# Pre-packed modulation weights, constant loads on the Activation queue, and row broadcasts done by TensorE transposes in the norms

A Trainium2 kernel in Tile, reviewed for correctness before it was run.

## The reference

~~~python
import jax
import jax.numpy as jnp
from jax import lax
import numpy as np
D_MODEL = 2048
BATCH = 1
SEQ = 256
DEPTH = 2
GRID_W = 64
CTX_LEN = 256
EPS = 1e-6
NA_HEADS = 16
NA_HEAD_DIM = 128
NA_WIDTH = NA_HEADS * NA_HEAD_DIM
NA_KH = 8
NA_KW = 16
SSD_HEAD_DIM = 64
SSD_WIDTH = D_MODEL
SSD_HEADS = SSD_WIDTH // SSD_HEAD_DIM
SSD_GROUPS = 8
SSD_HPG = SSD_HEADS // SSD_GROUPS
SSD_STATE = 128
SSD_CONV = 5
SSD_CHUNK = 128
SSD_XBC = SSD_WIDTH + 2 * SSD_GROUPS * SSD_STATE
SC_WIDTH = D_MODEL
SC_CONV = 3
MIX_WIDTH = NA_WIDTH + SSD_WIDTH
COL_Q = 0
COL_GATE_A = COL_Q + NA_WIDTH
COL_Z = COL_GATE_A + NA_WIDTH
COL_K = COL_Z + SSD_WIDTH
COL_V = COL_K + NA_WIDTH
COL_XBC = COL_V + NA_WIDTH
COL_DT = COL_XBC + SSD_XBC
EVEN_IN = COL_DT + 2 * SSD_HEADS
ODD_IN = 4 * SC_WIDTH
N_EVEN = (DEPTH + 1) // 2
N_ODD = DEPTH // 2
kernel_name = 'hybrid_natten_ssd_shortconv_dit'
def rms_norm(x, g):
    xf = x.astype(jnp.float32)
    y = xf * lax.rsqrt(jnp.mean(xf * xf, axis=-1, keepdims=True) + EPS)
    return (y * g.astype(jnp.float32)).astype(x.dtype)
def adaln(cond, w, b):
    m = jax.nn.silu(cond) @ w + b
    return jnp.split(m, 3, axis=-1)
def modulate(h, shift, scale):
    return h * (1 + scale) + shift
def cols(p, start, width, base):
    return p[..., start - base:start - base + width]
def heads(t, n, d):
    return t.reshape(*t.shape[:2], n, d)
def dw_conv(x, w, b=None):
    k = w.shape[0]
    y = lax.conv_general_dilated(x, w[:, None, :], window_strides=(1,), padding=[(k // 2, k // 2)],
                                 dimension_numbers=('NWC', 'WIO', 'NWC'), feature_group_count=x.shape[-1])
    return y if b is None else y + b
def neighbourhood_attention(q, k, v, k_ctx, v_ctx, rpb):
    b, seq, nh, dh = q.shape
    rows = seq // GRID_W
    kh = min(NA_KH, rows)
    scale = dh ** -0.5
    qg = q.reshape(b, rows, GRID_W, nh, dh)
    kg = k.reshape(b, rows, GRID_W, nh, dh)
    vg = v.reshape(b, rows, GRID_W, nh, dh)
    col = jnp.arange(GRID_W)
    col_start = jnp.clip(col - NA_KW // 2, 0, GRID_W - NA_KW)
    in_win = (col[None, :] >= col_start[:, None]) & (col[None, :] < col_start[:, None] + NA_KW)
    mask = jnp.broadcast_to(in_win[:, None, :], (GRID_W, kh, GRID_W)).reshape(GRID_W, kh * GRID_W)
    dc_idx = jnp.clip(col[None, :] - col[:, None], -(NA_KW - 1), NA_KW - 1) + NA_KW - 1
    def row_block(r):
        rs = jnp.clip(r - kh // 2, 0, rows - kh)
        qr = lax.dynamic_index_in_dim(qg, r, axis=1, keepdims=False)
        kb = lax.dynamic_slice_in_dim(kg, rs, kh, axis=1).reshape(b, kh * GRID_W, nh, dh)
        vb = lax.dynamic_slice_in_dim(vg, rs, kh, axis=1).reshape(b, kh * GRID_W, nh, dh)
        dr_idx = rs + jnp.arange(kh) - r + NA_KH - 1
        bias = rpb[:, dr_idx[None, :, None], dc_idx[:, None, :]].reshape(nh, GRID_W, kh * GRID_W)
        s_lat = jnp.einsum('bqhd,bkhd->bhqk', qr, kb).astype(jnp.float32) * scale + bias.astype(jnp.float32)
        s_lat = jnp.where(mask, s_lat, -jnp.inf)
        s_ctx = jnp.einsum('bqhd,bkhd->bhqk', qr, k_ctx).astype(jnp.float32) * scale
        pr = jax.nn.softmax(jnp.concatenate([s_lat, s_ctx], axis=-1), axis=-1).astype(v.dtype)
        return (jnp.einsum('bhqk,bkhd->bqhd', pr[..., :kh * GRID_W], vb)
                + jnp.einsum('bhqk,bkhd->bqhd', pr[..., kh * GRID_W:], v_ctx))
    out = lax.map(row_block, jnp.arange(rows))
    return jnp.moveaxis(out, 0, 1).reshape(b, seq, nh, dh)
def context_attention(q, k, v):
    s = jnp.einsum('bqhd,bkhd->bhqk', q, k).astype(jnp.float32) * q.shape[-1] ** -0.5
    pr = jax.nn.softmax(s, axis=-1).astype(v.dtype)
    return jnp.einsum('bhqk,bkhd->bqhd', pr, v)
def ssd_scan(x, dt, a, bm, cm, h0):
    b, seq = x.shape[:2]
    nc = seq // SSD_CHUNK
    def chunks(t):
        return jnp.moveaxis(t.reshape(b, nc, SSD_CHUNK, *t.shape[2:]), 1, 0)
    tri = jnp.tril(jnp.ones((SSD_CHUNK, SSD_CHUNK), bool))[None, :, :, None, None]
    def step(h, inp):
        xc, dtc, bc, cc = inp
        cs = jnp.cumsum(dtc * a, axis=1)
        seg = cs[:, :, None] - cs[:, None, :]
        decay = jnp.exp(jnp.where(tri, seg, -jnp.inf))
        cb = jnp.einsum('bign,bjgn->bijg', cc, bc)
        w = cb[..., None] * decay * dtc[:, None]
        y = jnp.einsum('bijgr,bjgrp->bigrp', w, xc)
        y = y + jnp.einsum('bign,bgrpn->bigrp', cc, h) * jnp.exp(cs)[..., None]
        to_end = jnp.exp(cs[:, -1:] - cs) * dtc
        h = h * jnp.exp(cs[:, -1])[..., None, None] + jnp.einsum('bjgn,bjgr,bjgrp->bgrpn', bc, to_end, xc)
        return h, y
    h, ys = lax.scan(step, h0, (chunks(x), chunks(dt), chunks(bm), chunks(cm)))
    return jnp.moveaxis(ys, 0, 1).reshape(x.shape), h
def ssd_final_state(x, dt, a, bm):
    cs = jnp.cumsum(dt * a, axis=1)
    to_end = jnp.exp(cs[:, -1:] - cs) * dt
    return jnp.einsum('bjgn,bjgr,bjgrp->bgrpn', bm, to_end, x)
def _flip(t, rev):
    return jnp.flip(t, axis=1) if rev else t
def bidirectional_ssd(lat, con, a, want_ctx):
    xs, dt, bm, cm = lat
    xs_c, dt_c, bm_c, cm_c = con
    b = xs.shape[0]
    y = jnp.zeros_like(xs)
    yc = jnp.zeros_like(xs_c) if want_ctx else None
    for d in range(2):
        rev = d == 1
        if want_ctx:
            h0 = jnp.zeros((b, SSD_GROUPS, SSD_HPG, SSD_HEAD_DIM, SSD_STATE), jnp.float32)
            yc_d, hc = ssd_scan(_flip(xs_c, rev), _flip(dt_c[:, :, d], rev), a[d], _flip(bm_c, rev), _flip(cm_c, rev), h0)
            yc = yc + _flip(yc_d, rev)
        else:
            hc = ssd_final_state(_flip(xs_c, rev), _flip(dt_c[:, :, d], rev), a[d], _flip(bm_c, rev))
        y_d, _ = ssd_scan(_flip(xs, rev), _flip(dt[:, :, d], rev), a[d], _flip(bm, rev), _flip(cm, rev), hc)
        y = y + _flip(y_d, rev)
    return y, yc
def ssd_inputs(p, base, conv_w, conv_b, dt_bias):
    b, seq = p.shape[:2]
    gn = SSD_GROUPS * SSD_STATE
    xbc = jax.nn.silu(dw_conv(cols(p, COL_XBC, SSD_XBC, base), conv_w, conv_b)).astype(jnp.float32)
    xs = xbc[..., :SSD_WIDTH].reshape(b, seq, SSD_GROUPS, SSD_HPG, SSD_HEAD_DIM)
    bm = xbc[..., SSD_WIDTH:SSD_WIDTH + gn].reshape(b, seq, SSD_GROUPS, SSD_STATE)
    cm = xbc[..., SSD_WIDTH + gn:].reshape(b, seq, SSD_GROUPS, SSD_STATE)
    dt_raw = cols(p, COL_DT, 2 * SSD_HEADS, base).astype(jnp.float32).reshape(b, seq, 2, SSD_GROUPS, SSD_HPG)
    dt = jax.nn.softplus(dt_raw + dt_bias.astype(jnp.float32).reshape(2, SSD_GROUPS, SSD_HPG))
    return xs, dt, bm, cm
def gated_group_rmsnorm(y, z, g):
    b, seq = y.shape[:2]
    yz = (y.reshape(b, seq, SSD_WIDTH) * jax.nn.silu(z.astype(jnp.float32))).reshape(b, seq, SSD_GROUPS, -1)
    yz = yz * lax.rsqrt(jnp.mean(yz * yz, axis=-1, keepdims=True) + EPS)
    return (yz.reshape(b, seq, SSD_WIDTH) * g.astype(jnp.float32)).astype(z.dtype)
def na_ssd_mixer(h, hc, w_in, conv_w, conv_b, a_log, dt_bias, d_skip, ssm_norm_g,
                 q_norm_g, k_norm_g, rpb, w_out, update_ctx):
    b, seq, _ = h.shape
    p = h @ w_in
    base = 0 if update_ctx else COL_K
    pc = hc @ w_in[:, base:]
    q = rms_norm(heads(cols(p, COL_Q, NA_WIDTH, 0), NA_HEADS, NA_HEAD_DIM), q_norm_g)
    k = rms_norm(heads(cols(p, COL_K, NA_WIDTH, 0), NA_HEADS, NA_HEAD_DIM), k_norm_g)
    v = heads(cols(p, COL_V, NA_WIDTH, 0), NA_HEADS, NA_HEAD_DIM)
    kc = rms_norm(heads(cols(pc, COL_K, NA_WIDTH, base), NA_HEADS, NA_HEAD_DIM), k_norm_g)
    vc = heads(cols(pc, COL_V, NA_WIDTH, base), NA_HEADS, NA_HEAD_DIM)
    ya = neighbourhood_attention(q, k, v, kc, vc, rpb).reshape(b, seq, NA_WIDTH)
    ya = ya * jax.nn.silu(cols(p, COL_GATE_A, NA_WIDTH, 0))
    a = -jnp.exp(a_log.astype(jnp.float32)).reshape(2, SSD_GROUPS, SSD_HPG)
    d = d_skip.astype(jnp.float32).reshape(SSD_GROUPS, SSD_HPG)[..., None]
    lat = ssd_inputs(p, 0, conv_w, conv_b, dt_bias)
    con = ssd_inputs(pc, base, conv_w, conv_b, dt_bias)
    y_ssd, yc_ssd = bidirectional_ssd(lat, con, a, update_ctx)
    yb = gated_group_rmsnorm(y_ssd + d * lat[0], cols(p, COL_Z, SSD_WIDTH, 0), ssm_norm_g)
    out = jnp.concatenate([ya, yb], axis=-1) @ w_out
    out_c = None
    if update_ctx:
        n_ctx = hc.shape[1]
        qc = rms_norm(heads(cols(pc, COL_Q, NA_WIDTH, 0), NA_HEADS, NA_HEAD_DIM), q_norm_g)
        yac = context_attention(qc, kc, vc).reshape(b, n_ctx, NA_WIDTH) * jax.nn.silu(cols(pc, COL_GATE_A, NA_WIDTH, 0))
        ybc = gated_group_rmsnorm(yc_ssd + d * con[0], cols(pc, COL_Z, SSD_WIDTH, 0), ssm_norm_g)
        out_c = jnp.concatenate([yac, ybc], axis=-1) @ w_out
    return out, out_c
def short_conv_mixer(h, w_in, conv_w, w_out):
    p = h @ w_in
    bg, cg, hv, g = jnp.split(p, 4, axis=-1)
    y = bg * dw_conv(cg * hv, conv_w)
    return (jax.nn.silu(g) * y) @ w_out
def setup_inputs(seed: int = 0) -> dict:
    key = jax.random.key(seed)
    ks = jax.random.split(key, 21)
    nrm = jax.random.normal
    dt0 = jnp.exp(jax.random.uniform(ks[11], (N_EVEN, 2, SSD_HEADS), minval=float(np.log(1e-3)), maxval=float(np.log(1e-1))))
    return {
        'x': nrm(ks[0], (BATCH, SEQ, D_MODEL), jnp.float32),
        'c': nrm(ks[1], (BATCH, D_MODEL), jnp.float32),
        'ctx': nrm(ks[2], (BATCH, CTX_LEN, D_MODEL), jnp.float32),
        'c_ctx': nrm(ks[3], (D_MODEL,), jnp.float32),
        'ada_w': nrm(ks[4], (DEPTH, D_MODEL, 3 * D_MODEL), jnp.float32) * (0.5 * D_MODEL ** -0.5),
        'ada_b': nrm(ks[5], (DEPTH, 3 * D_MODEL), jnp.float32) * 0.02,
        'norm_g': 1.0 + 0.05 * nrm(ks[6], (DEPTH, D_MODEL), jnp.float32),
        'na_ssd_w_in': nrm(ks[7], (N_EVEN, D_MODEL, EVEN_IN), jnp.float32) * D_MODEL ** -0.5,
        'ssd_conv_w': nrm(ks[8], (N_EVEN, SSD_CONV, SSD_XBC), jnp.float32) * SSD_CONV ** -0.5,
        'ssd_conv_b': nrm(ks[9], (N_EVEN, SSD_XBC), jnp.float32) * 0.02,
        'ssd_a_log': jnp.log(jax.random.uniform(ks[10], (N_EVEN, 2, SSD_HEADS), minval=1.0, maxval=16.0)),
        'ssd_dt_bias': dt0 + jnp.log(-jnp.expm1(-dt0)),
        'ssd_d': 1.0 + 0.1 * nrm(ks[12], (N_EVEN, SSD_HEADS), jnp.float32),
        'ssd_norm_g': 1.0 + 0.05 * nrm(ks[13], (N_EVEN, SSD_WIDTH), jnp.float32),
        'q_norm_g': 1.0 + 0.05 * nrm(ks[14], (N_EVEN, NA_HEAD_DIM), jnp.float32),
        'k_norm_g': 1.0 + 0.05 * nrm(ks[15], (N_EVEN, NA_HEAD_DIM), jnp.float32),
        'na_rpb': nrm(ks[16], (N_EVEN, NA_HEADS, 2 * NA_KH - 1, 2 * NA_KW - 1), jnp.float32) * 0.1,
        'na_ssd_w_out': nrm(ks[17], (N_EVEN, MIX_WIDTH, D_MODEL), jnp.float32) * MIX_WIDTH ** -0.5,
        'sc_w_in': nrm(ks[18], (N_ODD, D_MODEL, ODD_IN), jnp.float32) * D_MODEL ** -0.5,
        'sc_conv_w': nrm(ks[19], (N_ODD, SC_CONV, SC_WIDTH), jnp.float32) * SC_CONV ** -0.5,
        'sc_w_out': nrm(ks[20], (N_ODD, SC_WIDTH, D_MODEL), jnp.float32) * SC_WIDTH ** -0.5,
    }
def reference(x, c, ctx, c_ctx, ada_w, ada_b, norm_g, na_ssd_w_in, ssd_conv_w, ssd_conv_b,
              ssd_a_log, ssd_dt_bias, ssd_d, ssd_norm_g, q_norm_g, k_norm_g, na_rpb,
              na_ssd_w_out, sc_w_in, sc_conv_w, sc_w_out):
    for i in range(DEPTH):
        update_ctx = any(j % 2 == 0 for j in range(i + 1, DEPTH))
        needs_ctx = (i % 2 == 0) or update_ctx
        shift, scale, gate = adaln(c, ada_w[i], ada_b[i])
        h = modulate(rms_norm(x, norm_g[i]), shift[:, None], scale[:, None])
        if needs_ctx:
            shift_c, scale_c, gate_c = adaln(c_ctx, ada_w[i], ada_b[i])
            hc = modulate(rms_norm(ctx, norm_g[i]), shift_c, scale_c)
        if i % 2 == 0:
            e = i // 2
            y, yc = na_ssd_mixer(h, hc, na_ssd_w_in[e], ssd_conv_w[e], ssd_conv_b[e], ssd_a_log[e],
                                 ssd_dt_bias[e], ssd_d[e], ssd_norm_g[e], q_norm_g[e], k_norm_g[e],
                                 na_rpb[e], na_ssd_w_out[e], update_ctx)
        else:
            o = i // 2
            y = short_conv_mixer(h, sc_w_in[o], sc_conv_w[o], sc_w_out[o])
            yc = short_conv_mixer(hc, sc_w_in[o], sc_conv_w[o], sc_w_out[o]) if update_ctx else None
        x = x + gate[:, None] * y
        if update_ctx:
            ctx = ctx + gate_c * yc
    return x
_drawn_inputs = setup_inputs
def setup_inputs(seed=0):
    import zlib
    import numpy as np
    out = dict(_drawn_inputs(seed))
    spreads = {}
    factors = {'ctx': 3.036,
     'ssd_conv_b': 8.0,
     'ssd_d': 7.602,
     'ssd_norm_g': 4.706,
     'q_norm_g': 8.0,
     'k_norm_g': 8.0,
     'na_rpb': 64.0}
    for name, (base, spread) in spreads.items():
        noise = np.random.default_rng([zlib.crc32(name.encode()), seed]).standard_normal(out[name].shape)
        drawn = base * np.exp(spread * noise) if base else spread * noise
        out[name] = jnp.asarray(drawn.astype(out[name].dtype))
    for name, factor in factors.items():
        out[name] = (out[name] * factor).astype(out[name].dtype)
    return out
~~~

## The kernel before

This version passed the check below.

Parts that the change does not touch are left out, as marked.

~~~python
from collections import defaultdict, deque
from contextlib import ExitStack
import concourse.bass as bass
import concourse.tile as tile
from concourse import mybir
from concourse._compat import with_exitstack
F32 = mybir.dt.float32
F32R = mybir.dt.float32r
AF = mybir.ActivationFunctionType
ALU = mybir.AluOpType
AX = mybir.AxisListType
D = 2048
KB = 16
EPS = 1e-6
COL_Q, COL_G, COL_Z, COL_K, COL_V, COL_X = 0, 2048, 4096, 6144, 8192, 10240
COL_B, COL_C, COL_DT = 12288, 13312, 14336
_off = {}
_n = 0
for _name, _w in (("c", 16), ("cc", 16), ("g0", 16), ("ab0", 48), ("g1", 16), ("ab1", 48), ("cw", 160), ("cb", 32),
                  ("sg", 16), ("qg", 1), ("kg", 1), ("scw", 48), ("dtb", 1), ("alog", 1), ("dcol", 16)):
    _off[_name] = (_n, _n + _w)
    _n += _w
NSMALL, NFIRST = _n, 96
# ... lines 24 to 28 left out
NCONST, CFIRST = _n, 162
class Plan:
    NAMES = {"PE": "PE", "DVE": "DVE", "Activation": "ACT", "Pool": "POOL", "SP": "SP"}
    RATE = 270.0
# ... lines 33 to 102 left out
            d, lat = self.cost(e, op, i, ins, outs)
            if e == "DVE" and not self.psum(ins + outs) and self.pool[0] <= s < self.pool[1]:
                s = self.pool[1]
            if e == "POOL":
                self.pool = (s, s + d)
            self.t[e] = s + d
            free, done = s + d, s + d + lat
        for k in ki:
            self.r[k] = max(self.r[k], free)
            self.last[k[0]] = max(self.last[k[0]], free)
        for k in ko:
            self.w[k] = done
            self.last[k[0]] = max(self.last[k[0]], done)
        return b
class Task:
    def __init__(self, gen, tmps=0, halves=0):
        self.gen, self.tmps, self.halves, self.cond, self.on = gen, tmps, halves, None, False
@with_exitstack
def kernel_body(ctx: ExitStack, tc, x, cx, ada_w, ada_b, w_in, w_out, sc_in, sc_out, rpb, small, const,
                       strict, rows, out):
    nc = tc.nc
    PS = bass.MemoryType.PSUM
    sb = ctx.enter_context(tc.tile_pool(name="sb", bufs=1))
    pj = ctx.enter_context(tc.tile_pool(name="pj", bufs=1, space=PS))
    dr = ctx.enter_context(tc.tile_pool(name="dr", bufs=1, space=bass.MemoryType.DRAM))
    ctx.enter_context(tc.manual_schedule())
    V, S, G, T, DMA = nc.vector, nc.scalar, nc.gpsimd, nc.tensor, nc.sync
    DMA2 = nc.scalar
    plan = Plan()
    E = plan.add
    def st(shape, tag, dt=F32, name=None):
        return sb.tile(list(shape), dt, tag=tag, name=name or tag, bufs=1)
    def drt(shape, name):
        return dr.tile(list(shape), F32, name="dram_" + name)
    NTMP, NHALF, NRAW, NW = 9, 9, 5, 3
    free_t = [st([128, 512], f"tmp{k}") for k in range(NTMP)]
    free_h = [st([128, 256], f"half{k}") for k in range(NHALF)]
    free_b = [pj.tile([128, 512], F32, tag=f"bank{k}", name=f"bank{k}", bufs=1) for k in range(8)]
    free_r = [st([128, 1024], f"raw{k}") for k in range(NRAW)]
    WH = [st([128, 1024], f"wH{k}", F32R) for k in range(NW)]
    WL = [st([128, 1024], f"wL{k}", F32R) for k in range(NW)]
    KT, QT, Vt, gt = st([128, 4, 512], "KT", F32R), st([128, 4, 256], "QT", F32R), st([128, 4, 512], "Vt"), st([128, 4, 256], "gt")
    KL, QL = st([128, 4, 512], "KL", F32R), st([128, 4, 256], "QL", F32R)
    sz, xtm, yi = st([128, 4, 256], "sz"), st([128, 2, 512], "xtm"), st([128, 4, 256], "yi")
    PT = [st([128, 4, 256], f"PT{k}") for k in range(2)]
# ... lines 148 to 150 left out
    def take(pool):
        b = min(pool, key=lambda a: plan.last[a.tensor.name])
        pool[:] = [a for a in pool if a is not b]
        return b
    tmp, half, raw_ = (lambda: take(free_t)), (lambda: take(free_h)), (lambda: take(free_r))
    two = lambda ap: ap.rearrange("p (a b) -> p a b", a=2)
    four = lambda ap: ap.rearrange("p (a b) -> p a b", a=4)
    def mm(o, l, r, start, stop):
        E(T.matmul(o, l, r, start=start, stop=stop, skip_group_check=True))
    def turn(o, i):
        k = i.shape[0]
        E(T.transpose(o, i, ident if k == 128 else ident[:k, :k]))
    urgent, side, back = [], [], []
    got = set()
    HOR = ((urgent, 4500.0), (side, 2500.0), (back, 1500.0))
    budget = [NTMP, NHALF]
    reserve = [0]
    def spawn(q, gen, tmps=0, halves=0):
        q.append(Task(gen, tmps, halves))
    def cap(task, tmps, halves):
        budget[0] += task.tmps - tmps
# ... lines 172 to 229 left out
    def pump():
        splits_try()
        again = True
        while again:
            again = False
            for q, hor in HOR[:2] if hold[0] else HOR:
                for task in list(q):
                    if not begin(task):
                        continue
                    if task.cond == "end":
                        sweep(q)
                        continue
                    if may(task, hor, q is urgent):
                        run(q, task)
                        if task.cond == "end":
# ... lines 245 to 249 left out
    def force(ok, qs=(urgent, side)):
        pump()
        while not ok():
            best = None
            for q in qs:
                for task in list(q):
# ... lines 256 to 265 left out
                    else:
                        if len(free_b) < nb:
                            continue
                        when_ = max(plan.t["ACT" if eng == "AQ" else eng], plan.ready(f))
                    if best is None or when_ < best[0]:
                        best = (when_, q, task)
            if best is None:
                raise RuntimeError("nothing to emit: " + str([(k, t.on, t.cond if t.cond is None else t.cond[0],
                                   t.gen.__name__) for k, q in enumerate((urgent, side, back)) for t in q]) + str(budget)
                                   + str(len(free_b)))
            if best[2].cond[0] == "grow":
                grow(best[2])
            run(best[1], best[2])
            sweep(best[1])
            pump()
    def banks(n):
        force(lambda: len(free_b) >= n)
        return [take(free_b) for _ in range(n)]
    def bank():
        return take(free_b)
    def give(pool, *bs):
        pool.extend(bs)
    W_ = lambda eng, *aps, nb=0: (eng, aps, nb)
    when = lambda f: ("if", f, 0)
    sm = st([128, NSMALL], "small")
    E(DMA.dma_start(sm[:, :NFIRST], small[:, :NFIRST]))
    cs_ = st([128, NCONST], "const")
    E(DMA.dma_start(cs_[:, :CFIRST], const[:, :CFIRST]))
    P_ = lambda n: sm[:, _off[n][0]:_off[n][1]]
    C_ = lambda n: cs_[:, _coff[n][0]:_coff[n][1]]
    ident, strip, mask, mhalf = C_("ident"), C_("strip"), C_("mask"), C_("mhalf")
    U, ONES, L = strip[:, 0:128], strip[:, 128:256], strip[:, 256:384]
    loads, wq = deque(), deque()
    pos = dict(load=0, split=0, use=0)
    RAW, HL = {}, {}
    onload = {}
    later = deque()
    started = [False]
    ngem = [0]
    def issue():
        while (loads or later) and (free_r or (loads and callable(loads[0]))):
            if loads and callable(loads[0]):
                loads.popleft()()
                continue
            if later and (not loads or (ngem[0] < loads[0][7] and len(RAW) - ngem[0] >= 5 - loads[0][7])):
                kind, key, w, r0, nb, c0, n = later.popleft()
                ngem[0] += 1
            elif loads:
                kind, key, w, r0, nb, c0, n, _ = loads.popleft()
            else:
                return
            raw = raw_()
            v = raw[:, :nb * n].rearrange("p (b c) -> p b c", b=nb)
            E(DMA.dma_start(v, w[r0:r0 + nb * 128, c0:c0 + n].rearrange("(b p) c -> p b c", p=128)))
            RAW[key] = (raw, v)
    nw = [0]
    room = [2]
    def weight(w, r0, nb, c0, n):
        loads.append(("w", nw[0], w, r0, nb, c0, n, room[0]))
        nw[0] += 1
    lows = deque()
    def split():
        k = pos["split"]
        raw, v = RAW.pop(k)
        nb, n = v.shape[1], v.shape[2]
        if n == 64:
            while lows:
                low_part()
            W = WH[k % NW].rearrange("p (b c) -> p b c", b=nb)
            E(S.copy(W[:, :, :64], v))
            E(V.tensor_tensor(out=W[:, :, 64:], in0=v, in1=W[:, :, :64].bitcast(F32), op=ALU.subtract))
            HL[k] = (W, None)
            pos["split"] += 1
            give_raw(raw)
            issue()
            return
        H = WH[k % NW][:, :nb * n].rearrange("p (b c) -> p b c", b=nb)
        Lo = WL[k % NW][:, :nb * n].rearrange("p (b c) -> p b c", b=nb)
        E(S.copy(H, v))
        lows.append((k, H, Lo, v, raw))
        pos["split"] += 1
    def low_part():
        k, H, Lo, v, raw = lows.popleft()
        E(V.tensor_tensor(out=Lo, in0=v, in1=H.bitcast(F32), op=ALU.subtract))
        HL[k] = (H, Lo)
        give_raw(raw)
        issue()
    def lows_try():
        while lows and not hold[0] and plan.ready([lows[0][1]]) <= max(plan.t["PE"], plan.t["DVE"]) + 200:
            low_part()
    def split_half(b):
        raw, v = RAW[0]
        H, Lo = (w[0].rearrange("p (b c) -> p b c", b=2) for w in (WH, WL))
        E(S.copy(H[:, b], v[:, b]))
        def rest():
            E(V.tensor_tensor(out=Lo[:, b], in0=v[:, b], in1=H[:, b].bitcast(F32), op=ALU.subtract))
            if b:
                RAW.pop(0)
                HL[0] = (H, Lo)
                pos["split"] += 1
                give_raw(raw)
                issue()
        halfsplit.append(rest)
    def splits_try():
        if hold[0]:
# ... lines 371 to 375 left out
            split()
            lows_try()
    def use(ahead=0):
        k = pos["use"] + ahead
        while pos["split"] <= k:
            while pos["split"] not in RAW:
                issue()
                if pos["split"] not in RAW:
                    force(lambda: pos["split"] in RAW, (urgent, side, back))
            split()
        while k not in HL:
            low_part()
        splits_try()
        return HL.pop(k)
    def used():
        pos["use"] += 1
        splits_try()
    def q_ada(j, *parts):
        for part, base in ((0, 2048), (1, 0)):
            if parts and part not in parts:
                continue
            for q in range(4):
                loads.append(("a", ("ada", j, part, q), ada_w[0], q * 512, 4, base + j * 256, 256, 2))
    def q_proj(w, c0, nc_, rows=D):
        room[0] = 2 if w is w_in and c0 >= COL_K else 1
        nb = 1024 // nc_
        for r0 in range(0, rows, nb * 128):
            weight(w, r0, nb, c0, nc_)
    def give_raw(raw):
        if not (spare_names and started[0] and raw.tensor.name in spare_names):
            free_r.append(raw)
    def later_loads():
        started[0] = True
        free_r[:] = [a for a in free_r if a.tensor.name not in spare_names]
        for n in range(16):
            lay = 0 if n < 4 else 1
            c0 = 4096 + n * 512 if n < 4 else (n - 4) * 512
            for k in range(8):
                later.append(("g", ("gem", n, k), ada_w[lay], k * 256, 2, c0, 512))
    CK, CV, CQ, CG = (lambda a: COL_K + a * 512), (lambda a: COL_V + a * 512), (lambda a: a * 512), (lambda a: COL_G + a * 512)
    cpad = st([128, KB, 32], "Btm", name="cpad")
    E(V.memset(cpad, 0.0))
    cth = st([128, 32], "cth")
    E(S.activation(cth, sm[:, 0:32], AF.Tanh, scale=0.5))
    E(V.scalar_tensor_tensor(out=cth, in0=cth, scalar=1.0, in1=sm[:, 0:32], op0=ALU.add, op1=ALU.mult))
    csil = st([128, 32], "csil")
    E(V.tensor_scalar(out=csil, in0=cth, scalar1=0.5, scalar2=None, op0=ALU.mult))
    E(V.tensor_copy(cpad[:, :, 0], csil[:, 0:16]))
    E(V.tensor_copy(cpad[:, :, 1], csil[:, 16:32]))
    def w_seg(j, *cs):
        for c in cs:
            weight(w_in, j * 256, 2, c(0), 512)
    q_ada(0)
    w_seg(0, CK, CV, CQ)
    loads.append(lambda: x_load(2))
    loads.append(lambda: x_load(3))
    loads.append(lambda: E(DMA.dma_start(sm[:, NFIRST:], small[:, NFIRST:])))
    loads.append(lambda: E(DMA.dma_start(cs_[:, CFIRST:], const[:, CFIRST:])))
    weight(w_in, 0, 2, COL_B, 256)
    q_ada(1)
    for j in range(1, 8):
# ... lines 437 to 439 left out
        w_seg(j, CQ)
        weight(w_in, j * 256, 2, COL_B, 256)
    loads.append(later_loads)
    order = list(range(0, 6)) + list(range(8, 16)) + [6, 7]
    ssd_cols = lambda s: [(w_in, COL_B + s * 256, 256), (w_in, COL_C + s * 256, 256), (w_in, COL_X + s * 512, 512),
                          (w_in, COL_Z + s * 512, 512)]
    q_proj(w_in, CG(0), 512)
    for r0 in (0, 1024):
        weight(w_in, r0, 8, COL_DT, 64)
    for j_ in ssd_cols(0)[1:]:
        q_proj(*j_)
    for a in range(1, 4):
        qk = [(w_in, CQ(a), 512), (w_in, CK(a), 512)]
        gv = [(w_in, CG(a), 512), (w_in, CV(a), 512)]
        for j_ in qk + gv + ssd_cols(a) if a < 3 else qk + ssd_cols(a) + gv:
            q_proj(*j_)
    for ns in ((0, 512), (1024,), (1536,)):
        for ip in order:
            for c0 in ns:
                room[0] = 1
                weight(w_out, ip * 256, 2, c0, 512)
    for i in range(4):
        for part in (1, 2, 0, 3):
            q_proj(sc_in, part * D + i * 512, 512)
    for n in range(4):
        q_proj(sc_out, n * 512, 512)
    def rstd(o, s, n, eps, w):
        E(V.tensor_scalar(out=o, in0=s, scalar1=1.0 / n, scalar2=eps, op0=ALU.mult, op1=ALU.add))
        E(G.tensor_tensor(out=o, in0=o, in1=mhalf[:, :w], op=ALU.pow))
    XS = {}
# ... lines 470 to 781 left out
    rpbs = drt([16, 64, 320], "rpbs")
    E(DMA.dma_start(rpbs, bass.AP(tensor=rpb.tensor, offset=76, ap=[[465, 16], [0, 64], [1, 320]])))
    dcol = P_("dcol")
    for b_ in bias:
# ... lines 786 to 788 left out
    def put_mix(i, o):
        if free_rows[0] > i % 16:
            yield W_("ACT", o)
            hl = st([128, 2, 256], f"hH{i}" if i < 16 else f"hL{i - 16}", F32R, name=f"mix{i}")
            E(S.copy(hl[:, 0], o))
            yield W_("DVE", hl[:, 0])
            E(V.tensor_tensor(out=hl[:, 1], in0=o, in1=hl[:, 0].bitcast(F32), op=ALU.subtract))
            mH[i] = hl
            give(free_h, o)
            return
        yield W_("AQ", o)
        E(DMA2.dma_start(mixd[i], o))
        give(free_h, o)
        written.add(i)
    written = set()
    attn = [0]
    def kq_gen(key, a, ps, nt, stat, dst, low, banked):
# ... lines 806 to 815 left out
        def norm(t):
            kn = kns[t] = tmp()
            E(V.tensor_tensor(out=four(kn), in0=ps[t].rearrange("p (h d) -> p h d", h=4),
                              in1=stat[:, 4 * t:4 * t + 4].unsqueeze(2).to_broadcast([128, 4, 128]), op=ALU.mult))
            if banked:
                give(free_b, ps[t])
# ... lines 822 to 825 left out
        for t in range(nt):
            yield W_("PE", kns[t], nb=1)
            pt = bank()
            for h in range(4):
                turn(pt[:, h * 128:(h + 1) * 128], kns[t][:, h * 128:(h + 1) * 128])
            o = slice(t * 128, (t + 1) * 128)
            yield W_("ACT", pt)
            if key == "K":
                give(free_t, kns[t])
                E(S.copy(dst[:, :, o], four(pt)))
                yield W_("DVE", dst[:, :, o])
                E(V.tensor_tensor(out=low[:, :, o], in0=four(pt), in1=dst[:, :, o].bitcast(F32), op=ALU.subtract))
            else:
                E(S.mul(dst[:, :, o], four(pt), gqk))
                yield W_("DVE", dst[:, :, o])
                E(V.scalar_tensor_tensor(out=low[:, :, o], in0=four(pt), scalar=gqk, in1=dst[:, :, o].bitcast(F32),
                                         op0=ALU.mult, op1=ALU.subtract))
                give(free_t, kns[t])
            give(free_b, pt)
        got.add((key, a))
    def v_gen(a, ps):
        yield when(lambda: not (attn[0] < 8 * a))
        for t in range(4):
            yield W_("ACT", ps[t])
            E(S.copy(Vt[:, t, :], ps[t]))
            give(free_b, ps[t])
        got.add(("V", a))
    def silu2_gen(key, a, ps, dst, ok):
        yield when(lambda: ok())
        for b in range(2):
            yield W_("ACT", ps[b])
            th = tmp()
            E(S.activation(th, ps[b], AF.Tanh, scale=0.5))
            yield W_("DVE", th)
            E(V.scalar_tensor_tensor(out=dst[:, 2 * b:2 * b + 2, :].rearrange("p b c -> p (b c)"), in0=th, scalar=1.0,
                                     in1=ps[b], op0=ALU.add, op1=ALU.mult))
            give(free_t, th)
            give(free_b, ps[b])
        got.add((key, a))
    b0 = rpbs[0, :, :]
    PHL, VHL = [], [st([128, 4, 128], f"V{k}", F32R) for k in "HL"]
    s4s = [st([128, 8], f"s4_{k}") for k in range(4)]
    def head_gen(a, h):
# ... lines 869 to 872 left out
        for r in range(4):
            E(DMA.dma_start(bt[64 * (r % 2):64 * (r % 2) + 64, r // 2, :].rearrange("p (a b) -> p a b", a=4),
                            bass.AP(tensor=b0.tensor, offset=b0.offset + hd * 64 * 320 + (7 - r) * 31 - 61,
                                    ap=[[319, 64], [31, 4], [1, 64]])))
        yield W_("DVE", bt)
        bv = bt[:, 0:2, :].rearrange("p q (r c) -> p (q r) c", c=64)
        E(V.tensor_tensor(out=bv, in0=bv, in1=mask.unsqueeze(1).to_broadcast([128, 8, 64]), op=ALU.add))
        sps = {}
        def score(qt):
# ... lines 882 to 899 left out
        def trans(qt):
            pt = bank()
            for kt in range(4):
                turn(pt[:, kt * 128:(kt + 1) * 128], sps[qt][:, kt * 128:(kt + 1) * 128])
            give(free_t, sps[qt])
            return pt
# ... lines 906 to 922 left out
        PH, PL = PHL
# ... lines 924 to 936 left out
        VH, VL = VHL
# ... lines 938 to 1180 left out
    def group_gen(s, gi):
# ... lines 1182 to 1188 left out
        CB = tmp()
# ... lines 1190 to 1195 left out
        for b in range(2):
            yield W_("SP", csr)
            rows = []
            for hh in range(2):
                rw = tmp()
                r0 = csr[4 * g + 2 * b + hh, :]
                E(DMA.dma_start(two(rw), bass.AP(tensor=r0.tensor, offset=r0.offset, ap=[[0, 128], [32 * 256, 2], [1, 256]])))
                rows.append(rw)
            for hh in range(2):
                h = 4 * g + 2 * b + hh
                rw = rows[hh]
                Dm, M = rw[:, 0:256], rw[:, 256:512]
                yield W_("ACT", rw)
# ... lines 1209 to 1227 left out
                yield W_("DVE", M, Dm)
                o = rows[0][:, hh * 256:hh * 256 + 256]
                E(V.tensor_tensor(out=o, in0=Dm, in1=M, op=ALU.mult))
                Ds.append(o)
            give(free_t, rows[1])
            if b:
                give(free_t, CB)
            both_rows.append(rows[0])
        yield W_("PE", Ds[3], nb=1)
        py = bank()
        for b in range(2):
            for c in range(2):
                for hh in range(2):
                    c0 = (2 * gi + b) * 128 + hh * 64
                    mm(py[64 * hh:64 * hh + 64, b * 256 + c * 128:b * 256 + (c + 1) * 128], xtm[:, c, c0:c0 + 64],
                       Ds[2 * b + hh][:, c * 128:(c + 1) * 128], b == 0 and c == 0, True)
        give(free_t, *both_rows)
        yield ("cap", 0, 4)
        for b in range(2):
            y, sq = half(), half()
            yield W_("DVE", py)
            E(V.tensor_tensor(out=y, in0=py[:, b * 256:b * 256 + 256], in1=yi[:, 2 * gi + b, :], op=ALU.add))
# ... lines 1250 to 1253 left out
            E(S.activation(sq, y, AF.Square))
            ys.append(y)
            sqs.append(sq)
        ssd_done[0] += 1
        yield W_("DVE", sqs[1])
        E(V.tensor_tensor(out=sqs[0], in0=sqs[0], in1=sqs[1], op=ALU.add))
        give(free_h, sqs[1])
        yield ("cap", 0, 3)
        yield W_("PE", sqs[0], nb=1)
        pst = bank()
        for t in range(2):
            mm(pst[:, t:t + 1], sqs[0][:, t * 128:(t + 1) * 128], ONES[:, :1], t == 0, True)
        give(free_h, sqs[0])
        yield ("cap", 0, 3)
        yield W_("DVE", pst)
        r2 = r2s[g % 2]
        E(V.tensor_scalar(out=r2, in0=pst[:, 0:2], scalar1=1.0 / 256, scalar2=4 * EPS, op0=ALU.mult, op1=ALU.add))
        give(free_b, pst)
        E(G.tensor_tensor(out=r2, in0=r2, in1=mhalf[:, :2], op=ALU.pow))
        yield W_("DVE", r2)
        dg = half()
        for t in range(2):
            E(V.tensor_scalar(out=dg[:, t * 128:(t + 1) * 128], in0=ident, scalar1=r2[:, t:t + 1], scalar2=None, op0=ALU.mult))
        yield W_("PE", dg, nb=1)
        Rb = bank()
        for t in range(2):
            mm(Rb[:, t * 128:(t + 1) * 128], ONES, dg[:, t * 128:(t + 1) * 128], t == 0, True)
        give(free_h, dg)
        yield W_("DVE", Rb)
        for b in range(2):
            i = 2 * g + b
            o = ys[b]
            E(V.scalar_tensor_tensor(out=o, in0=o, scalar=P_("sg")[:, i:i + 1], in1=Rb[:, :256], op0=ALU.mult, op1=ALU.mult))
        give(free_b, Rb)
        yield ("cap", 0, 2)
        for b in range(2):
            yield from put_mix(16 + 2 * g + b, ys[b])
    r2s = [st([128, 2], f"r2_{k}") for k in range(2)]
    Btm[0] = st([128, 2, 4, 128], "Btm", name="Btmt")
    spawn(urgent, kq_gen("K", 0, parK, 4, statk, KT, KL, False), 4)
    spawn(urgent, kq_gen("Q", 0, psQ, 2, statq, QT, QL, True), 2)
    def do_g(a, nxt):
        psG = banks(2)
        proj(512, 256, psG, nxt)
        spawn(urgent, silu2_gen("G", a, psG, gt, lambda: attn[0] >= 8 * a and (a or ("K", 0) in got)), 1)
    def do_ssd(s, nxt):
# ... lines 1300 to 1320 left out
    for k in range(2):
        W, _ = use()
# ... lines 1323 to 1377 left out
    at = [0]
    def res_gen(k, c0, ps):
        cols = slice(c0, c0 + 512)
        yield when(lambda: n_back[0] >= 3)
        yield W_("SP", mrow[0:1])
        g2 = []
        for t in range(2):
            yield when(lambda: at[0] >= 9 + 3 * t or k in passed)
            gb, xr = tmp(), tmp()
            E(DMA.dma_start(gb, mrow[0, cols].partition_broadcast(128)))
            E(DMA.dma_start(xr, x[t * 128:(t + 1) * 128, cols]))
            g2.append((gb, xr))
        for t in range(2):
            gb, xr = g2[t]
            yield when(lambda: x1 and (k in passed or ("rows", k, t) in got))
            yield W_("DVE", ps[t], gb)
            E(V.tensor_tensor(out=gb, in0=ps[t], in1=gb, op=ALU.mult))
# ... lines 1395 to 1402 left out
            got.add(("sq", k, t))
        done.append(k)
    A1 = st([128, KB], "A1")
    S1 = M1[:, 0]
    r1 = st([128, 2], "r1")
    h1 = {}
    rb1 = []
# ... lines 1410 to 1412 left out
    def turn_gen():
# ... lines 1414 to 1418 left out
        for kp in range(0, KB, 2):
# ... lines 1420 to 1422 left out
            for b in range(2):
                for t in range(2):
                    turn(pt[:, b * 256 + t * 128:b * 256 + (t + 1) * 128], x1[t][:, (kp + b) * 128:(kp + b + 1) * 128])
            if kp == 14:
                keep_up(8)
                yield when(lambda: ("sq", 3, 1) in got)
            for b in range(2):
                kb = kp + b
                if kp < 8 or kp == 14:
                    yield W_("ACT", pt)
                    E(S.activation(late[kb], pt[:, b * 256:(b + 1) * 256], AF.Copy, scale=A1[:, kb:kb + 1]))
                else:
                    held[kb] = pt
                got.add(("turn", kb))
            if kp < 8 or kp == 14:
                give(free_b, pt)
    def keep_up(n):
        pt = bank()
        for _ in range(n):
            turn(pt[:, :128], ident)
        give(free_b, pt)
    s3 = st([128, 2], "s3")
    def norm_gen():
        yield when(lambda: all(("sq", k, 1) in got for k in range(3)))
        yield W_("DVE", ss1)
        E(V.tensor_reduce(out=s3, in_=ss1[:, :, 0:3], axis=AX.X, op=ALU.add))
        E(V.tensor_scalar(out=s3, in0=s3, scalar1=D * EPS, scalar2=None, op0=ALU.add))
        dg = half()
        rb = None
        for t in range(2):
            dt_ = dg[:, t * 128:(t + 1) * 128]
            yield when(lambda: ("sq", 3, t) in got)
            yield W_("DVE", ss1[:, t])
            r = r1[:, t:t + 1]
            E(V.tensor_scalar(out=r, in0=ss1[:, t, 3:4], scalar1=s3[:, t:t + 1], scalar2=1.0 / D, op0=ALU.add, op1=ALU.mult))
            E(G.tensor_tensor(out=r, in0=r, in1=mhalf[:, :1], op=ALU.pow))
            ahead = t == 0 and pos["split"] < pos["use"] + NW and pos["split"] in RAW
            if ahead:
                split()
            yield W_("DVE", r1[:, t:t + 1])
            E(V.tensor_scalar(out=dt_, in0=ident, scalar1=r1[:, t:t + 1], scalar2=None, op0=ALU.mult))
            if ahead:
                while lows:
                    low_part()
            yield W_("PE", dt_, nb=0 if t else 1)
            if t == 0:
                rb = bank()
            mm(rb[:, t * 128:(t + 1) * 128], ONES, dt_, t == 0, True)
        keep_up(6)
        give(free_h, dg)
        hls = {}
        def low(kb):
            E(V.scalar_tensor_tensor(out=hls[kb][:, 1], in0=late[kb], scalar=S1[:, kb:kb + 1], in1=hls[kb][:, 0].bitcast(F32),
                                     op0=ALU.add, op1=ALU.subtract))
            hL[kb] = hls[kb][:, 1]
            h1[kb] = hls[kb].rearrange("p a b -> p (a b)")
        base = pos["use"]
        r2 = None
        for kb in range(KB):
            yield when(lambda: ("turn", kb) in got and (kb < 6 or pos["use"] >= base + kb // 2 - 2))
            yield W_("DVE", rb if r2 is None else r2, held[kb] if kb in held else late[kb])
            if kb not in held:
                E(V.tensor_tensor(out=late[kb], in0=late[kb], in1=rb[:, :256] if r2 is None else r2, op=ALU.mult))
            else:
                E(V.scalar_tensor_tensor(out=late[kb], in0=held[kb][:, (kb % 2) * 256:(kb % 2) * 256 + 256], scalar=A1[:, kb:kb + 1],
                                         in1=r2, op0=ALU.mult, op1=ALU.mult))
                if kb % 2:
                    give(free_b, held[kb])
# ... lines 1491 to 1496 left out
            if kb == 3:
                r2 = half()
                E(S.copy(r2, rb[:, :256]))
                give(free_b, rb)
            if kb in (1, 3) and pos["split"] < pos["use"] + NW and pos["split"] in RAW:
                split()
        low(KB - 1)
        give(free_h, r2)
    NTAIL = 13
    kcol = 0
    for ns in ((0, 512), (1024,), (1536,)):
        pss = [banks(2) for n in ns]
        for ip in range(16):
# ... lines 1510 to 1512 left out
            if ip == 8:
                for k, (n, ps) in enumerate(zip(ns, pss)):
                    spawn(urgent, res_gen(kcol + k, n, ps), 4)
            force(lambda: mH[2 * order[ip] + 1] is not None)
            hold[0] = len(passed) == 3 and ip >= NTAIL
            if hold[0]:
                if ip > NTAIL:
                    continue
                force(lambda: all(mH[2 * order[q] + 1] is not None for q in range(NTAIL, 16)))
                ws = [use(q) for q in range(16 - NTAIL)]
                spawn(urgent, norm_gen(), 0, 1)
                for t in range(2):
                    for q, (H, Lo) in enumerate(ws):
# ... lines 1526 to 1529 left out
                        if t:
                            used()
                    got.add(("rows", 3, t))
                    pump()
                continue
# ... lines 1535 to 1537 left out
        if len(ns) == 2:
            force(lambda: attn[0] == 32 and not side)
            x1 += [st([128, D], "KT", name="x1a"), st([128, D], "Vt", name="x1b")]
            spawn(side, turn_gen())
            turns = side[-1]
# ... lines 1543 to 1589 left out
    def bg_gen(i, ps):
        for b in range(4):
            bg = yield from both(ps[b])
            yield W_("DVE", bg, v[:, b, :])
            E(V.tensor_tensor(out=v[:, b, :], in0=bg, in1=v[:, b, :], op=ALU.mult))
            give(free_h, bg)
    def gg_gen(i, ps):
        for b in range(4):
            kb = 4 * i + b
            gg = yield from both(ps[b])
            yield W_("ACT", gg)
            th = half()
            E(S.activation(th, gg, AF.Tanh, scale=0.5))
            yield W_("DVE", v[:, b, :])
            E(V.tensor_tensor(out=v[:, b, :], in0=gg, in1=v[:, b, :], op=ALU.mult))
            yield W_("DVE", th)
            E(V.scalar_tensor_tensor(out=v[:, b, :], in0=th, scalar=1.0, in1=v[:, b, :], op0=ALU.add, op1=ALU.mult))
            give(free_h, gg, th)
            yield W_("ACT", v[:, b, :])
            hl = st([128, 2, 256], f"hH{kb}", F32R, name=f"y2_{kb}")
            E(S.copy(hl[:, 0], v[:, b, :]))
            E(V.tensor_tensor(out=hl[:, 1], in0=v[:, b, :], in1=hl[:, 0].bitcast(F32), op=ALU.subtract))
            y2[kb] = hl
    for i in range(4):
        for part, gen in ((1, cg_gen), (2, hv_gen), (0, bg_gen), (3, gg_gen)):
            ps = banks(4)
            for kb in range(0, KB, 2):
                force(lambda: hL[kb + 1] is not None)
                chunk(kb, "both", ps, kb == 0, kb == KB - 2, lambda i: (h1[i], None))
            spawn(urgent, ordered(4 * i + (1, 2, 0, 3).index(part), gen(i, ps)), 0, {0: 1, 3: 2}.get(part, 0))
    def fin_gen(n, ps):
        cols = slice(n * 512, (n + 1) * 512)
        yield when(lambda: n_back[0] >= 15)
        gb, o = tmp(), tmp()
        yield W_("SP", mrow[3:4])
        E(DMA.dma_start(gb, mrow[3, cols].partition_broadcast(128)))
        for t in range(2):
            if t:
                o = tmp()
            yield W_("DVE", ps[t], gb)
            E(V.tensor_tensor(out=o, in0=ps[t], in1=gb, op=ALU.mult))
            give(free_b, ps[t])
            E(V.tensor_tensor(out=o, in0=o, in1=x1[t][:, cols], op=ALU.add))
            yield W_("SP", o)
            E(DMA.dma_start(out[t * 128:(t + 1) * 128, cols], o))
            give(free_t, o)
        give(free_t, gb)
    for n in range(4):
        if n == 1:
            force(lambda: n_back[0] >= 15, (urgent, back))
        ps = banks(2)
        for kb in range(0, KB, 2):
            force(lambda: y2[kb + 1] is not None)
            chunk(kb, "act", ps, kb == 0, kb == KB - 2, lambda i: (y2[i][:, 0], y2[i][:, 1]))
        spawn(urgent, fin_gen(n, ps), 3)
    force(lambda: not urgent, (urgent,))
_INS = ['x', 'cx', 'ada_w', 'ada_b', 'w_in', 'w_out', 'sc_in', 'sc_out', 'rpb', 'small', 'const', 'strict', 'rows']
def kernel(**inputs):
    import numpy as np
    import concourse.bacc as bacc
    from concourse.bass_utils import run_bass_kernel_spmd
    f = lambda n: np.asarray(inputs[n])
    chan = lambda v: np.asarray(v).reshape(-1, 128).T
    def col(v):
        o = np.zeros((128, 1), np.float32)
        o[:v.size, 0] = v.ravel()
        return o
    small = np.concatenate([
        chan(f('c')), chan(f('c_ctx')), chan(f('norm_g')[0]), chan(f('ada_b')[0]), chan(f('norm_g')[1]), chan(f('ada_b')[1]),
        chan(f('ssd_conv_w')[0]), chan(f('ssd_conv_b')[0]), chan(f('ssd_norm_g')[0]), col(f('q_norm_g')), col(f('k_norm_g')),
        chan(f('sc_conv_w')[0]), col(f('ssd_dt_bias')), col(f('ssd_a_log')),
        chan(np.repeat(f('ssd_d')[0], 64))], axis=1)
    j = np.arange(128)
    qc, kc = j % 64, np.arange(64)
    start = np.clip(qc - 8, 0, 48)
    ok = (kc[None] >= start[:, None]) & (kc[None] < start[:, None] + 16)
    one = lambda m: m.astype(np.float32)
    le, lt = one(j[:, None] <= j[None]), one(j[:, None] < j[None])
    o = np.ones((128, 128), np.float32)
    const = np.concatenate([
        np.eye(128, dtype=np.float32), one((j[:, None] % 32) == np.arange(2)[None]), np.full((128, 32), -0.5, np.float32),
        le, o, le.T, np.where(ok, 0, -1e30).astype(np.float32)], axis=1)
    strict = np.stack([lt.T, lt], axis=1)
    arr = {
        'x': f('x')[0], 'cx': f('ctx')[0], 'ada_w': f('ada_w'), 'ada_b': f('ada_b'), 'w_in': f('na_ssd_w_in')[0],
        'w_out': f('na_ssd_w_out')[0], 'sc_in': f('sc_w_in')[0], 'sc_out': f('sc_w_out')[0], 'rpb': f('na_rpb')[0],
        'small': small, 'const': const, 'strict': strict,
        'rows': np.concatenate([f('ssd_dt_bias')[0].reshape(1, 64), f('ssd_a_log')[0].reshape(1, 64)], axis=1)}
    nc = bacc.Bacc("TRN2", target_bir_lowering=False, num_devices=1, dynamic_dma_scratch_size=1024)
    arrays, args = {}, []
    for n in _INS:
        a = np.ascontiguousarray(arr[n])
        arrays[f"in_{n}"] = a
        args.append(nc.dram_tensor(f"in_{n}", a.shape, mybir.dt.from_np(a.dtype), kind="ExternalInput").ap())
    args.append(nc.dram_tensor("out_0", (256, D), F32, kind="ExternalOutput").ap())
    with tile.TileContext(nc) as tc:
        kernel_body(tc, *args)
    r = run_bass_kernel_spmd(nc, [arrays], core_ids=[0])
    return r.results[0]["out_0"].reshape(1, 256, D)
~~~

## The change

The change trims the start and two latency chains of the kernel. The layer-0 shift and scale weights are packed on the host into 64 contiguous [128, 1024] blocks, so that each load is one dense transfer, and the first constants move to the Activation queue so that the SP queue starts on the bulk loads. In both norms, the reciprocal root is spread over partitions by transposing a zero-step view of its column, in place of building a diagonal on VectorE and multiplying it by ones. For the last attention block, two of the four V evacuations go to VectorE to share the work with ScalarE.

~~~diff
--- before.py
+++ after.py
@@ -117,9 +117,9 @@
 class Task:
     def __init__(self, gen, tmps=0, halves=0):
         self.gen, self.tmps, self.halves, self.cond, self.on = gen, tmps, halves, None, False
 @with_exitstack
-def kernel_body(ctx: ExitStack, tc, x, cx, ada_w, ada_b, w_in, w_out, sc_in, sc_out, rpb, small, const,
+def kernel_body(ctx: ExitStack, tc, x, cx, ada0, ada_w, ada_b, w_in, w_out, sc_in, sc_out, rpb, small, const,
                        strict, rows, out):
     nc = tc.nc
     PS = bass.MemoryType.PSUM
     sb = ctx.enter_context(tc.tile_pool(name="sb", bufs=1))
@@ -287,11 +287,11 @@
         pool.extend(bs)
     W_ = lambda eng, *aps, nb=0: (eng, aps, nb)
     when = lambda f: ("if", f, 0)
     sm = st([128, NSMALL], "small")
-    E(DMA.dma_start(sm[:, :NFIRST], small[:, :NFIRST]))
+    E(DMA2.dma_start(sm[:, :NFIRST], small[:, :NFIRST]))
     cs_ = st([128, NCONST], "const")
-    E(DMA.dma_start(cs_[:, :CFIRST], const[:, :CFIRST]))
+    E(DMA2.dma_start(cs_[:, :CFIRST], const[:, :CFIRST]))
     P_ = lambda n: sm[:, _off[n][0]:_off[n][1]]
     C_ = lambda n: cs_[:, _coff[n][0]:_coff[n][1]]
     ident, strip, mask, mhalf = C_("ident"), C_("strip"), C_("mask"), C_("mhalf")
     U, ONES, L = strip[:, 0:128], strip[:, 128:256], strip[:, 256:384]
@@ -315,9 +315,12 @@
             else:
                 return
             raw = raw_()
             v = raw[:, :nb * n].rearrange("p (b c) -> p b c", b=nb)
-            E(DMA.dma_start(v, w[r0:r0 + nb * 128, c0:c0 + n].rearrange("(b p) c -> p b c", p=128)))
+            if w is ada0:
+                E(DMA.dma_start(raw, ada0[r0]))
+            else:
+                E(DMA.dma_start(v, w[r0:r0 + nb * 128, c0:c0 + n].rearrange("(b p) c -> p b c", p=128)))
             RAW[key] = (raw, v)
     nw = [0]
     room = [2]
     def weight(w, r0, nb, c0, n):
@@ -390,13 +393,13 @@
     def used():
         pos["use"] += 1
         splits_try()
     def q_ada(j, *parts):
-        for part, base in ((0, 2048), (1, 0)):
+        for part in range(2):
             if parts and part not in parts:
                 continue
             for q in range(4):
-                loads.append(("a", ("ada", j, part, q), ada_w[0], q * 512, 4, base + j * 256, 256, 2))
+                loads.append(("a", ("ada", j, part, q), ada0, 8 * j + 4 * part + q, 4, 0, 256, 2))
     def q_proj(w, c0, nc_, rows=D):
         room[0] = 2 if w is w_in and c0 >= COL_K else 1
         nb = 1024 // nc_
         for r0 in range(0, rows, nb * 128):
@@ -845,10 +848,11 @@
         got.add((key, a))
     def v_gen(a, ps):
         yield when(lambda: not (attn[0] < 8 * a))
         for t in range(4):
-            yield W_("ACT", ps[t])
-            E(S.copy(Vt[:, t, :], ps[t]))
+            on_dve = a == 3 and t % 2
+            yield W_("DVE" if on_dve else "ACT", ps[t])
+            E(V.tensor_copy(Vt[:, t, :], ps[t]) if on_dve else S.copy(Vt[:, t, :], ps[t]))
             give(free_b, ps[t])
         got.add(("V", a))
     def silu2_gen(key, a, ps, dst, ok):
         yield when(lambda: ok())
@@ -1269,17 +1273,12 @@
         r2 = r2s[g % 2]
         E(V.tensor_scalar(out=r2, in0=pst[:, 0:2], scalar1=1.0 / 256, scalar2=4 * EPS, op0=ALU.mult, op1=ALU.add))
         give(free_b, pst)
         E(G.tensor_tensor(out=r2, in0=r2, in1=mhalf[:, :2], op=ALU.pow))
-        yield W_("DVE", r2)
-        dg = half()
-        for t in range(2):
-            E(V.tensor_scalar(out=dg[:, t * 128:(t + 1) * 128], in0=ident, scalar1=r2[:, t:t + 1], scalar2=None, op0=ALU.mult))
-        yield W_("PE", dg, nb=1)
+        yield W_("PE", r2, nb=1)
         Rb = bank()
         for t in range(2):
-            mm(Rb[:, t * 128:(t + 1) * 128], ONES, dg[:, t * 128:(t + 1) * 128], t == 0, True)
-        give(free_h, dg)
+            turn(Rb[:, t * 128:(t + 1) * 128], r2[:, t:t + 1].to_broadcast([128, 128]))
         yield W_("DVE", Rb)
         for b in range(2):
             i = 2 * g + b
             o = ys[b]
@@ -1446,31 +1445,26 @@
         yield when(lambda: all(("sq", k, 1) in got for k in range(3)))
         yield W_("DVE", ss1)
         E(V.tensor_reduce(out=s3, in_=ss1[:, :, 0:3], axis=AX.X, op=ALU.add))
         E(V.tensor_scalar(out=s3, in0=s3, scalar1=D * EPS, scalar2=None, op0=ALU.add))
-        dg = half()
         rb = None
         for t in range(2):
-            dt_ = dg[:, t * 128:(t + 1) * 128]
             yield when(lambda: ("sq", 3, t) in got)
             yield W_("DVE", ss1[:, t])
             r = r1[:, t:t + 1]
             E(V.tensor_scalar(out=r, in0=ss1[:, t, 3:4], scalar1=s3[:, t:t + 1], scalar2=1.0 / D, op0=ALU.add, op1=ALU.mult))
             E(G.tensor_tensor(out=r, in0=r, in1=mhalf[:, :1], op=ALU.pow))
             ahead = t == 0 and pos["split"] < pos["use"] + NW and pos["split"] in RAW
             if ahead:
                 split()
-            yield W_("DVE", r1[:, t:t + 1])
-            E(V.tensor_scalar(out=dt_, in0=ident, scalar1=r1[:, t:t + 1], scalar2=None, op0=ALU.mult))
             if ahead:
                 while lows:
                     low_part()
-            yield W_("PE", dt_, nb=0 if t else 1)
+            yield W_("PE", r, nb=0 if t else 1)
             if t == 0:
                 rb = bank()
-            mm(rb[:, t * 128:(t + 1) * 128], ONES, dt_, t == 0, True)
+            turn(rb[:, t * 128:(t + 1) * 128], r.to_broadcast([128, 128]))
         keep_up(6)
-        give(free_h, dg)
         hls = {}
         def low(kb):
             E(V.scalar_tensor_tensor(out=hls[kb][:, 1], in0=late[kb], scalar=S1[:, kb:kb + 1], in1=hls[kb][:, 0].bitcast(F32),
                                      op0=ALU.add, op1=ALU.subtract))
@@ -1642,9 +1636,9 @@
             force(lambda: y2[kb + 1] is not None)
             chunk(kb, "act", ps, kb == 0, kb == KB - 2, lambda i: (y2[i][:, 0], y2[i][:, 1]))
         spawn(urgent, fin_gen(n, ps), 3)
     force(lambda: not urgent, (urgent,))
-_INS = ['x', 'cx', 'ada_w', 'ada_b', 'w_in', 'w_out', 'sc_in', 'sc_out', 'rpb', 'small', 'const', 'strict', 'rows']
+_INS = ['x', 'cx', 'ada0', 'ada_w', 'ada_b', 'w_in', 'w_out', 'sc_in', 'sc_out', 'rpb', 'small', 'const', 'strict', 'rows']
 def kernel(**inputs):
     import numpy as np
     import concourse.bacc as bacc
     from concourse.bass_utils import run_bass_kernel_spmd
@@ -1669,10 +1663,12 @@
     const = np.concatenate([
         np.eye(128, dtype=np.float32), one((j[:, None] % 32) == np.arange(2)[None]), np.full((128, 32), -0.5, np.float32),
         le, o, le.T, np.where(ok, 0, -1e30).astype(np.float32)], axis=1)
     strict = np.stack([lt.T, lt], axis=1)
+    ada0 = np.stack([f('ada_w')[0][q * 512:(q + 1) * 512, b + j * 256:b + j * 256 + 256].reshape(4, 128, 256).transpose(1, 0, 2)
+                     for j in range(8) for b in (2048, 0) for q in range(4)]).reshape(64, 128, 1024)
     arr = {
-        'x': f('x')[0], 'cx': f('ctx')[0], 'ada_w': f('ada_w'), 'ada_b': f('ada_b'), 'w_in': f('na_ssd_w_in')[0],
+        'x': f('x')[0], 'cx': f('ctx')[0], 'ada0': ada0, 'ada_w': f('ada_w'), 'ada_b': f('ada_b'), 'w_in': f('na_ssd_w_in')[0],
         'w_out': f('na_ssd_w_out')[0], 'sc_in': f('sc_w_in')[0], 'sc_out': f('sc_w_out')[0], 'rpb': f('na_rpb')[0],
         'small': small, 'const': const, 'strict': strict,
         'rows': np.concatenate([f('ssd_dt_bias')[0].reshape(1, 64), f('ssd_a_log')[0].reshape(1, 64)], axis=1)}
     nc = bacc.Bacc("TRN2", target_bir_lowering=False, num_devices=1, dynamic_dma_scratch_size=1024)
~~~

## The check

The check is the build for the chip, then a run in the instruction-level simulator with its race detector on. The run must end, and the outputs must be finite and agree with the reference within bounds. The ways it can end:

A. it passes
B. a data race: two accesses to the same memory (SBUF, PSUM or DRAM) that nothing orders, a PSUM bank conflict among them
C. a semaphore race: a wait that different increments can meet, or an increment or clear that is not ordered with a wait and can change what the wait sees
D. deadlock or hang: instructions wait on each other for ever, whether the build finds the cycle, the simulator stops, or the run times out
E. NaN or inf turns up in an output or on the way
F. wrong values: finite, but they differ from the reference by more than the check allows
G. a read of memory that was never written or still holds another tile's data, or an access out of bounds
H. the build refuses the kernel: no space, an operand or instruction that the hardware rules do not allow, or a check of the builder such as low-precision accumulation
I. the chip stops the program with an error

## The review, before the run

Packed weights. `q_ada` queues block `8 * j + 4 * part + q` with part 0 meaning base 2048. The host stacks `for j in range(8) for b in (2048, 0) for q in range(4)`, which gives the same index, with a maximum of 63 out of 64. Within a block, the host's `reshape(4, 128, 256).transpose(1, 0, 2)` puts row `q*512 + b*128 + p`, column `c` at `[p, b*256 + c]`. The old rearrange `"(b p) c -> p b c"` into `v` gave exactly this. `nb * n` is 4·256 = 1024, so `dma_start(raw, ada0[r0])` fills the whole tile and `v` views all of it. The load tuple still has eight fields. `w is ada0` compares the same argument object, while the `gem` loads carry `ada_w[lay]` and take the other branch. `_INS`, `arr` and the `kernel_body` signature all place `ada0` after `cx`.

Transpose as broadcast. `turn` computes `in.T @ ident`. With `in[p, m] = r2[p, t]` for every m, the output is `Rb[m, n] = r2[n, t]`. The old `ONES.T @ diag(r2)` gave the same thing. Shapes are [128,128] for all three operands, and PSUM and source are both F32. Two transposes share one bank on disjoint columns. Clearing written-bits does not clear data (the Trainium skill, PSUM page), and nothing accumulates here. The kernel already packs four transposes per bank in `trans` and `kq_gen`. All 128 partitions of `r2` and `r1` are written by VectorE and then by the Pool `pow`, so no unwritten value enters the product.

The operand form is the new part: a zero-step free dimension on a TensorE input. Partitions come from dim 0 with a row step, and the later dimension is an element step of 0, which the access pattern can encode. `to_broadcast` already feeds VectorE from `stat` and `mask`. A builder rule against it on TensorE is the main remaining risk.

Reuse of `r2s[g % 2]`. The read moves from VectorE to PE and now waits for a bank: `yield W_("PE", r2, nb=1)`. A fault would need group g+2 to emit its `r2` write before group g emits this read. Group g+2 needs its own `py` and `pst` banks first, and group g is already waiting for a bank with its input ready about a Pool operation later. Tile orders the emitted accesses.

`norm_gen`. `r` is bound afresh for each t. The columns of `r1` are disjoint, so the write of column 1 may run beside the PE read of column 0. `rb` is taken at t=0 under `nb=1`. `split()` is now followed directly by `low_part()`, and the subtraction still depends on the ScalarE copy, so it costs only VectorE time. In the hold phase the users are two projection banks, three `held`, one for kp=14, `rb`, and one momentary `keep_up` bank; even if all were held together, that is eight of eight and no more than before.

Half-tile budgets. Both `dg` tiles are gone. The group's `("cap", 0, 3)` now over-reserves by one, and `norm_gen` still has one half for its later `r2`. Neither can run short.

V evacuation. `on_dve` is true only for a = 3 with t = 1 or 3. Each t has its own bank and its own `Vt[:, t, :]`, so ScalarE and VectorE never share a bank here. The copy is F32 to F32, and the bank is given back after the copy is emitted.

Constants on ACT. `sm[:, :NFIRST]` and `cs_[:, :CFIRST]` are disjoint from the remainders loaded later on SP. `ident` and `mhalf` lie in the first 162 columns (128 + 2 + 32). The first ScalarE reader waits on the DMA's completion, and the queue already carries the `put_mix` stores.

Numerics: the broadcast is a pass-through of the same fp32 value.

The least trusted place is the zero-step operand in `turn(...to_broadcast([128, 128]))`. After it comes the altered planner timing, which could end in `"nothing to emit"` or an empty bank list when the kernel is built.

A 82%, B 3%, C 1%, D 3%, E 1%, F 3%, G 1%, H 5%, I 1%.

Forecast: A

## The result

The version passed the check. It also gave the right result on a Trainium2 chip.

## Which parts matter

Each of these was run through the same check:

- the change without its part at lines 319 to 394 (from `E(DMA.dma_start(v, w[r0:r0 + nb * 128, c0:c0 + n].rearrange("(b p) c -`) of the kernel before: was refused by the build ("IndexError: slice (Some(0), Some(512), None) for dimension 0 is out of range [0, 64] for [64, 128, 1024] /   line 1679, in kernel: kernel_body(tc, *args) /   line 480, in kernel_body: issue()")

## Why

The full version passed, and one run with a part left out bears on it directly.

**Packed weights: queue entry and loader.** That run restored lines 319 to 394, which put back the old loader in `issue()` and the old loop header of `q_ada`, in which `part` still runs over 0 and 1. The queue line in `q_ada`, at line 398, lies outside the range, so it still named `ada0`. The build refused it with "slice (Some(0), Some(512), None) for dimension 0 is out of range [0, 64] for [64, 128, 1024]". That is `w[r0:r0 + nb * 128, ...]` with r0 = 0 and nb = 4, a row slice taken of a block index. So, with the queue entries changed, a loader branch such as `if w is ada0:` is needed. It also shows that the identity test holds in the full version, since an `ada0` load falling into the `else` branch would take that same slice.

**Packed weights: values.** Only the arithmetic and the passing comparison cover these. The host's order `for j in range(8) for b in (2048, 0) for q in range(4)` gives block `8 * j + 4 * part + q`. The `reshape(4, 128, 256).transpose(1, 0, 2)` puts row `b*128 + p` of the 512-row slice at `[p, b*256 + c]`, as the old rearrange did. With the bases swapped, or without the `transpose`, every shape would still fit and the values would be finite and wrong (not run).

**Transpose as broadcast.** `turn` gives `in.T @ ident`. With `r2[:, t:t + 1].to_broadcast([128, 128])` as input, `Rb[m, n] = r2[n, t]`, which is what ones times a diagonal gave. In a plain matmul with the two inputs exchanged, the result would be `r2[m, t]`: constant along each row, finite and wrong (not run). All 128 rows of `r2` and `r1` are written before the read, so no NaN from unwritten memory enters. The Trainium skill, PSUM page, says that a first matmul clears written-bits and not data, so the second transpose in the bank leaves the first one's columns intact. `trans` and `kq_gen` already pack four per bank. The build and the simulator accepted the zero-step operand.

**Lifetime of the statistic.** `r2s[g % 2]` is now read by TensorE after `yield W_("PE", r2, nb=1)`. Formerly `dg` took a copy before the wait for a bank. Tile orders accesses as emitted, so group g+2 must not emit its write before group g emits this read. The pass shows that the order came out right in this build. No printed line enforces it, and some of the group's lines are left out.

**Banks and halves.** `Rb` still asks for one bank, and `rb` still has `nb=0 if t else 1`, so demand for banks is unchanged. Both `dg` halves are gone, while the group's second `("cap", 0, 3)` and the one half given to `norm_gen` remain. The reservations are therefore at least what is taken.

**V evacuation.** Only a = 3 with t = 1 or 3 goes to VectorE. Each t has its own bank and its own `Vt[:, t, :]`. `got.add(("V", a))` still comes after all four copies are emitted.

**Constants on the Activation queue.** The moved loads cover the same first columns as before: 16+16+16+48 = 96 for `small` and 128+2+32 = 162 for `const`. The later loads write disjoint columns. Tile makes readers wait on the transfers.

**Not settled.** The norms, the V copies and the queue move were not run separately. No run shows a time, so no gain in speed is shown.

## On a chip

A simulator pass alone leaves open whether TensorE on silicon reads an operand with a free step of zero as intended: the Trainium skill's SBUF page says later dimensions are plain element steps, but its TensorE measurements there are of a one-row step. The run shown on a Trainium2 chip gave the right result, which closes this for this kernel and its inputs; timing on the chip is not shown.

## The review in hindsight

The forecast was right. Two worked steps carried it: the match of `8 * j + 4 * part + q` against the host's loop order and layout, and the derivation that the transposed broadcast gives `r2[n, t]` in every row. The remark that `w is ada0` picks out the packed loads is borne out by the pass together with the refused run, in which an `ada0` load in the old branch failed at once; the refused run says nothing of the `gem` loads.

One argument was weaker than it read. For `r2s[g % 2]` the review said "group g is already waiting for a bank with its input ready about a Pool operation later". That is a likelihood about emission order. No line was quoted that holds back group g+2, and the change can lengthen the time for which `r2` must survive, since the read now also waits for a bank. An emission gate between groups would have closed it; the old copy into `dg` only narrowed it, as that copy too came after a yield, `yield W_("DVE", r2)`.

The count "eight of eight" also draws on code only partly printed. The sounder half of that sentence is "no more than before", which the unchanged `nb` values support.

## What to carry to other kernels

When a load's source is repacked, change the queue entry, the loader and the host layout together, and compare index and layout term by term. A mismatch between queue and loader was refused here by the build; a wrong packing of the same shape would have nothing but the value comparison to catch it.

When a staging copy is removed, look for the next write to the original and for the line that keeps it behind the new, later reader. When a transpose replaces a matmul against ones, write out which index survives in the output, and check that every partition of the input has been written.
